# A change to a kernel

A Trainium2 kernel in raw Bass. Each change is traced through the code before it is run; then its result is given, and at the end why.

## The inputs

From the reference program:

~~~python
D_MODEL = 1024
BATCH = 1
SEQ = 1024
DEPTH = 1
DEC_BATCH = 8
DEC_SEQ = 1
PAST_LEN = 8192
PAGE_SIZE = 128
E_CONV = D_MODEL
E_POOL = D_MODEL
CONV_WIDTH = 31
CONV_BUF = CONV_WIDTH - 1
POOL_WINDOWS = (2, 4, 8, 16)
N_POOL_GROUPS = len(POOL_WINDOWS)
POOL_GROUP = E_POOL // N_POOL_GROUPS
POOL_BUF = max(POOL_WINDOWS) - 1
N_BRANCH = 2
D_IN = 3 * E_CONV + 2 * E_POOL + N_BRANCH * D_MODEL
RMS_EPS = 1e-6
LN_EPS = 1e-5
kernel_name = "conv_pool_gated_hybrid_step"
_drawn_inputs = setup_inputs
def setup_inputs(seed: int = 0) -> dict:
    key = jax.random.key(seed)
    ks = jax.random.split(key, 24)
    f32 = jnp.float32
    nrm = lambda k, s, sc: jax.random.normal(k, s, f32) * sc
    return {
        "x_prompt": nrm(ks[0], (BATCH, SEQ, D_MODEL), 1.0),
        "x_sample": nrm(ks[1], (DEC_BATCH, DEC_SEQ, D_MODEL), 1.0),
        "state_conv": nrm(ks[2], (DEPTH, DEC_BATCH, CONV_BUF, E_CONV), 1.0),
        "state_pool": nrm(ks[3], (DEPTH, DEC_BATCH, POOL_BUF, E_POOL), 1.0),
        "c_prompt": nrm(ks[4], (BATCH, D_MODEL), 1.0),
        "c_sample": nrm(ks[5], (DEC_BATCH, D_MODEL), 1.0),
        "w_ada": nrm(ks[6], (DEPTH, D_MODEL, 3 * D_MODEL), 0.5 * D_MODEL ** -0.5),
        "b_ada": nrm(ks[7], (DEPTH, 3 * D_MODEL), 0.01),
        "g_norm": 1.0 + nrm(ks[8], (DEPTH, D_MODEL), 0.02),
        "w_in": nrm(ks[9], (DEPTH, D_MODEL, D_IN), D_MODEL ** -0.5),
        "w_dw": nrm(ks[10], (DEPTH, CONV_WIDTH, E_CONV), CONV_WIDTH ** -0.5),
        "b_dw": nrm(ks[11], (DEPTH, E_CONV), 0.01),
        "ln_g": 1.0 + nrm(ks[12], (DEPTH, E_CONV), 0.02),
        "ln_b": nrm(ks[13], (DEPTH, E_CONV), 0.01),
        "w_a_out": nrm(ks[14], (DEPTH, E_CONV, D_MODEL), E_CONV ** -0.5),
        "w_grp": nrm(ks[15], (DEPTH, N_POOL_GROUPS, POOL_GROUP, POOL_GROUP), POOL_GROUP ** -0.5),
        "pool_scale": 1.0 + nrm(ks[16], (DEPTH, E_POOL), 0.1),
        "w_b_out": nrm(ks[17], (DEPTH, E_POOL, D_MODEL), E_POOL ** -0.5),
        "w_out": nrm(ks[18], (DEPTH, D_MODEL, D_MODEL), D_MODEL ** -0.5),
        "g_final": 1.0 + nrm(ks[19], (D_MODEL,), 0.02),
    }
def setup_inputs(seed=0):
    import zlib
    import numpy as np
    out = dict(_drawn_inputs(seed))
    spreads = {}
    factors = {'b_ada': 4.135,
     'g_norm': 2.839,
     'b_dw': 8.0,
     'ln_g': 8.0,
     'ln_b': 8.0,
     'pool_scale': 5.896,
     'g_final': 2.836}
    for name, (base, spread) in spreads.items():
        noise = np.random.default_rng([zlib.crc32(name.encode()), seed]).standard_normal(out[name].shape)
        drawn = base * np.exp(spread * noise) if base else spread * noise
        out[name] = __import__('jax').numpy.asarray(drawn.astype(out[name].dtype))
    for name, factor in factors.items():
        out[name] = (out[name] * factor).astype(out[name].dtype)
    return out
~~~

## The kernel

This version passes the check below. Parts that the changes do not touch are left out, as marked.

~~~python
from contextlib import ExitStack
import concourse.bass as bass
from concourse import mybir
F32 = mybir.dt.float32
F32R = mybir.dt.float32r
ACT = mybir.ActivationFunctionType
ALU = mybir.AluOpType
AX_X = mybir.AxisListType.X
P = 128
D = 1024
SEQ = 1024
NSAMP = 8
TOK = SEQ + NSAMP
CHUNKS = 3
CW = TOK // CHUNKS
KT = D // P
# ... lines 17 to 19 left out
POOL_MAX = 16
POOL_BUF = POOL_MAX - 1
DOUBLINGS = 4
NMOD = 1 + NSAMP
ADA_CHUNK = 512
ADA_BLOCKS = ADA_CHUNK // P
QUAD = 32
QUADS = P // QUAD
QCOLS = TOK // QUADS
TOKBS = 4
TOKB = CW // TOKBS
RMS_EPS = 1e-6
LN_EPS = 1e-5
HALF = TOK // 2
HALVES = (slice(0, HALF), slice(HALF, TOK))
QW = HALF // 2
KH = KT // 2
FORM_COLS = KH * P
RAW_SLOTS = 5
# ... lines 39 to 45 stand in the diff
    ("pool_in", 1), ("pool_z", 1), ("merge_b", 0), ("merge_a", 1), ("conv_z", 1), ("glu_gate", 2),
    ("glu_value", 2), ("pool_in", 2), ("pool_z", 2), ("merge_b", 1), ("conv_z", 2), ("merge_a", 2),
# ... lines 48 to 51 left out
N = len(PAIR_ORDER)
PAIR_OF = {pair: n for n, pair in enumerate(PAIR_ORDER)}
MIX_IN = {3: (0, 0), 4: (0, 1), 9: (1, 0), 10: (1, 1), 16: (2, 0), 17: (2, 1), 23: (3, 0), 24: (3, 1)}
# ... lines 55 to 62 stand in the diff
OUT_AT = {item: i for i, item in enumerate(OUT_ITEMS)}
FIRST_STRASSEN = JOB_OUT + 2
# ... lines 65 to 67 left out
def item_table():
    items = [(form, 0) for form in ("P1", "P5", "P6", "P2", "P7")]
    for n in range(1, N):
        if n in MIX_IN:
            items += [("P1", n), ("P3", n - 1), ("P4", n - 1), ("P6", n), ("MIX", n), ("P7", n), ("P2", n), ("P5", n)]
        else:
            items += [("P1", n), ("P3", n - 1), ("P6", n), ("P4", n - 1), ("P7", n), ("P5", n), ("P2", n)]
    return items + [("P4", N - 1), ("P3", N - 1)]
# ... lines 76 to 83 stand in the diff
T_OF = {"P6": 0, "P7": 1, "P5": 2, "P4": 3}
def act_output_table():
    done = {}
    for q, (form, n) in enumerate(ITEMS):
# ... lines 88 to 124 left out
    form, n = ITEMS[slot - 1]
# ... lines 126 to 128 left out
    if form in ("P5", "P3"):
# ... lines 130 to 195 left out
LAST_ORDER = [0, 2, 1]
B_HI = [0, 1, 2, 3, 8, 9, 10, 11]
B_LO = [4, 5, 6, 7, 12, 13, 14, 15]
# ... lines 199 to 205 stand in the diff
    with ExitStack() as ctx:
        base = (nc.sbuf_base + 31) // 32 * 32
        def at(name, shape, dt, offset):
            return nc.alloc_sbuf_tensor_at(name, [P] + shape, dt, offset=offset)
        ROW = TOK * 4
        zone_h = base
        zone_g = zone_h + 2 * KT * ROW
        zone_b = zone_g + 2 * KT * ROW
        zone_rest = zone_b + KT * ROW + 448
        hr = at("hr", [2 * KT, TOK], F32R, zone_h)
        hf = at("hf", [2 * KT, TOK], F32, zone_h)
        gr = at("gr", [2 * KT, TOK], F32R, zone_g)
        gf = at("gf", [2 * KT, TOK], F32, zone_g)
        bf = at("bf", [KT, TOK], F32, zone_b)
        br = at("br", [KT, TOK], F32R, zone_b)
        tr = at("tr", [4, 2, KH, HALF], F32R, zone_g)
        tf = at("tf", [4, 2, KH, HALF], F32, zone_g)
# ... lines 223 to 239 left out
        raw5 = place("raw5", [RAW_SLOTS, FORM_COLS], F32)
        w_raw = at("w_raw", [2, KT * P], F32, zone_rest)
# ... lines 242 to 244 left out
        w_hi = at("w_hi", [2, KT * P], F32R, pool_at)
        w_lo = at("w_lo", [2, KT * P], F32R, pool_at + 2 * KT * P * 4)
# ... lines 247 to 250 left out
        pool_s1 = place("pool_s1", [POOL_MAX + SEQ], F32)
# ... lines 252 to 262 left out
        ada_b = place("ada_b", [6, ADA_BLOCKS], F32)
        c_act = place("c_act", [KT, QUAD], F32)
        pick = place("pick", [NMOD], F32)
        mod = place("mod", [6, ADA_BLOCKS, NMOD], F32)
        one = place("one", [1], F32)
        eps = place("eps", [3], F32)
        ones = one[:].broadcast_to([P, P])
# ... lines 270 to 280 stand in the diff
        x_rstd = stage_hi[:, 0, 0:QCOLS]
# ... lines 282 to 284 left out
        ps8 = ctx.enter_context(nc.psum_tensor("ps8", [P, 8, 512], F32))
        ps = ps8[:, 0:6, :].rearrange("p (s c) t -> p s c t", s=2)
        aux = ps8[:, 6:8, :]
        def ps_job(s):
            return ps[:, s % 2, :, 0:CW]
        def bank_a(n):
# ... lines 291 to 296 stand in the diff
            kind = PAIR_ORDER[n][0]
# ... lines 298 to 304 left out
        def out_t(form, part, full=False):
            j = T_OF[form]
# ... lines 307 to 320 stand in the diff
            if q >= LAST:
# ... lines 322 to 335 left out
        def cols(c):
            return slice(c * CW, (c + 1) * CW)
        def sem(name):
            return ctx.enter_context(nc.semaphore(name))
# ... lines 340 to 345 left out
        raw_full = [sem("raw_full0"), sem("raw_full1")]
        first_half_loaded = [sem("first_half_loaded0"), sem("first_half_loaded1")]
        raw_loaded = [sem(f"raw_loaded{i}") for i in range(RAW_SLOTS)]
# ... lines 349 to 351 left out
        sigb_loaded = [sem(f"sigb_loaded{i}") for i in range(4)]
# ... lines 353 to 359 stand in the diff
# ... lines 360 to 382 left out
        t_summed = sem("t_summed")
        t_hi_done = sem("t_hi_done")
        t_lo_done = sem("t_lo_done")
        gate_done = sem("gate_done")
        gate_rows_ready = sem("gate_rows_ready")
        gate_turned = sem("gate_turned")
        gate_ready = sem("gate_ready")
        w_hi_done = sem("w_hi_done")
        w_lo_done = sem("w_lo_done")
        pe_done = sem("pe_done")
        act_evac = sem("act_evac")
        sum_first = [sem(f"sum_first{i}") for i in range(6)]
        sum_copied = [sem("sum_copied0"), sem("sum_copied1")]
        sum_added = [sem("sum_added0"), sem("sum_added1")]
        item_hi = sem("item_hi")
        item_lo = sem("item_lo")
        item_done = sem("item_done")
        seeded = sem("seeded")
        u2_ready = sem("u2_ready")
        u3_ready = sem("u3_ready")
        c11_out = sem("c11_out")
        c12_out = sem("c12_out")
        c21_out = sem("c21_out")
        c22_out = sem("c22_out")
# ... lines 407 to 412 left out
        dve_evac = sem("dve_evac")
# ... lines 414 to 420 left out
        b_lo_done = sem("b_lo_done")
# ... lines 422 to 426 left out
        y_var_done = sem("y_var_done")
# ... lines 428 to 432 left out
        a_lo_done = sem("a_lo_done")
        m_full = sem("m_full")
        m_hi_done = sem("m_hi_done")
        m_lo_done = sem("m_lo_done")
# ... lines 437 to 449 left out
        def _(sp):
# ... lines 451 to 544 left out
            def load_main(s):
                if s < JOB_B + 4:
# ... lines 547 to 553 stand in the diff
            for k in range(2, 4):
                sp.wait_ge(stage_free[k], 16 * len(STORES))
            sp.dma_start(hf[:, KT:KT + 2, :], t["sig_b"][:, 0:2]).then_inc(sigb_loaded[0], 16)
# ... lines 557 to 572 left out
            sp.dma_start(hf[:, 0:KT, :], t["silu_z"]).then_inc(siluz_loaded, 16)
            for s in range(JOB_B + 6, JOB_A + 2):
# ... lines 575 to 591 stand in the diff
            def load_out_item(i):
# ... lines 593 to 599 left out
                if form == "P1":
                    source = t["w_main"][tile][:, lower]
                elif form == "P2":
                    source = t["w_main"][tile][:, upper]
                elif form == "P4":
                    source = t["w_main"][tile + 1][:, upper]
                else:
# ... lines 607 to 613 stand in the diff
            sp.wait_ge(x_new_ready, 1)
# ... lines 615 to 620 left out
            load_x(5)
# ... lines 622 to 633 stand in the diff
                sp.dma_start(t["y"][:, m0:m1, columns], hf[:, KT + m0:KT + m1, columns]).then_inc(out_stored, 16)
            sp.wait_ge(out_stored, 16 * len(OUT_PARTS))
# ... lines 636 to 642 stand in the diff
            return t["w_sums"][2 * c:2 * c + 2, n].rearrange("a p c -> p a c")
# ... lines 644 to 694 left out
        def _(pe):
# ... lines 696 to 801 left out
            def block_product(q, bank, x_hi, x_lo, n_k=KH, start=False):
                wh, wl = ring(q)
                for k in range(n_k):
                    w_cols = slice(k * P, (k + 1) * P)
                    for c in range(2):
                        t_cols = slice(c * QW, (c + 1) * QW)
                        nc.tensor.matmul(bank[:, c, :], wh[:, w_cols], x_hi[:, k, t_cols], start=start and k == 0, stop=False,
                                         skip_group_check=True)
                        nc.tensor.matmul(bank[:, c, :], wh[:, w_cols], x_lo[:, k, t_cols], start=False, stop=False,
                                         skip_group_check=True)
                    for c in range(2):
                        t_cols = slice(c * QW, (c + 1) * QW)
                        last = nc.tensor.matmul(bank[:, c, :], wl[:, w_cols], x_hi[:, k, t_cols], start=False, stop=(k == n_k - 1),
                                                skip_group_check=True)
                return last
# ... lines 817 to 862 left out
            def job(s_par, hi, lo, after_k=None, before_k=None):
                for k in range(KT):
                    if before_k:
                        before_k(k)
                    last = k_step(s_par, k, slice(k * P, (k + 1) * P), hi[k], lo[k], KT)
                    if after_k:
                        after_k(k)
                last.then_inc(pe_done, 1)
# ... lines 871 to 888 left out
            def job_pairs(first, count, hi, lo):
                for s in range(first, first + count):
                    pe.wait_ge(w_lo_done, lo_count(s))
                    pe.wait_ge(dve_evac, s - 1 - JOB_B)
                    job(s % 2, hi, lo)
# ... lines 894 to 920 left out
            def single(s, hi, lo, before_k=None):
                pe.wait_ge(w_lo_done, lo_count(s))
                pe.wait_ge(dve_evac, s - 1 - JOB_B)
                job(s % 2, hi, lo, before_k=before_k)
            def gate_chunk(n):
                pe.wait_ge(gate_loaded, 16 * (n + 1))
                for k in range(KT):
                    last = modulation_product(aux[:, n, :], k, gate_raw)
                last.then_inc(gate_done, 1)
            def gate_turn(n):
# ... lines 931 to 951 stand in the diff
                if form == "P1":
                    pe.wait_ge(dve_evac, FIRST_STRASSEN - 1 + (n - OUT_A) - JOB_B)
                    block_product(OUT_SPLIT + i, bank_a(n), gr[:, 0:KH, HALVES[0]], gr[:, KT:KT + KH, HALVES[0]], start=True).then_inc(item_done, 1)
# ... lines 955 to 1020 left out
        def _(act):
            def split_hi(slot, n, loaded):
                act.wait_ge(raw_full[slot], loaded)
                nc.scalar.activation(w_hi[:, slot, 0:n], w_raw[:, slot, 0:n], ACT.Copy).then_inc(w_hi_done, 1)
# ... lines 1025 to 1089 left out
            def item_split(q):
                n = item_columns(q)
                if q < 2:
                    act.wait_ge(pe_done, 3)
                elif q < 6:
# ... lines 1095 to 1106 stand in the diff
                act.wait_ge(pe_done, s + 1)
# ... lines 1108 to 1140 left out
            def b_split_hi(e):
                if e < 6:
                    act.wait_ge(b_loaded[e], 16)
                    nc.scalar.activation(gr[:, B_HI[e], :], gf[:, B_LO[e], :], ACT.Copy).then_inc(b_hi_done, 1)
# ... lines 1145 to 1150 stand in the diff
                act.wait_ge(item_done, slot)
# ... lines 1152 to 1187 left out
                if slot in POOL_HI_AT:
                    g, x = POOL_HI_AT[slot]
                    act.wait_ge(p_ready, 2 * g + x + 1)
# ... lines 1191 to 1201 stand in the diff
                    b_split_hi(1)
# ... lines 1203 to 1205 left out
            store_tile(N - 1, 0)
# ... lines 1207 to 1213 stand in the diff
            for c in range(CHUNKS):
                act.wait_ge(mean_done, c + 1)
                nc.scalar.activation(row_mean[:, cols(c)], aux[:, c % 2, 0:CW], ACT.Copy).then_inc(mean_ready, 1)
            for e in range(KT):
                if e == 5:
                    split_for(JOB_B + 1)
# ... lines 1220 to 1225 stand in the diff
            def silu_y(e):
# ... lines 1227 to 1232 left out
            for e in range(KT):
                act.wait_ge(a_full, e + 1)
                nc.scalar.activation(br[:, e, :], full_a, ACT.Copy).then_inc(a_hi_done, 1)
                if e in (1, 3, 5):
                    split_for(JOB_B + 4 + e // 2)
# ... lines 1238 to 1251 stand in the diff
                nc.scalar.activation(square, row, ACT.Square).then_inc(x_new_squared, 1)
                act.wait_ge(x_new_squared, n + 1)
                nc.scalar.activation(row, row, ACT.Copy, scale=vecs[:, G_FINAL, m:m + 1]).then_inc(x_new_scaled, 1)
            def tile_square(n, m):
                if n >= 2:
# ... lines 1257 to 1273 stand in the diff
            out_t_hi("P7", 2)
# ... lines 1275 to 1280 left out
            item_split(OUT_SPLIT + 3)
# ... lines 1282 to 1288 stand in the diff
                    nc.scalar.activation(halves(u2_out), bank_a(n), ACT.Copy).then_inc(u2_ready, 1)
# ... lines 1290 to 1321 left out
        def _(dve):
            v = nc.vector
            links = [0]
            def link(ins):
                links[0] += 1
                ins.then_inc(dve_chain, 1)
                dve.wait_ge(dve_chain, links[0])
# ... lines 1329 to 1331 left out
            def wide(ap, n):
                return ap.unsqueeze(2).broadcast_to([P, ap.shape[1], n])
# ... lines 1334 to 1416 left out
            def item_lo_part(q):
                n = item_columns(q)
                dve.wait_ge(item_hi, q + 1)
                hi, lo = ring(q)
                v.tensor_tensor(lo[:, 0:n], raw5[:, raw_slot(q), 0:n], hi[:, 0:n].bitcast(F32), ALU.subtract).then_inc(item_lo, 1)
# ... lines 1422 to 1518 left out
            def tap(g, x):
# ... lines 1520 to 1528 left out
                ins = v.scalar_tensor_tensor(out=y, in0=conv_u[:, x, k:k + SEQ], scalar=par_all[:, g, x, k:k + 1], in1=y,
# ... lines 1530 to 1577 left out
                b_split_lo(e)
# ... lines 1579 to 1585 stand in the diff
                dve.wait_ge(pe_done, s + 1)
                dve.wait_ge(sigb_loaded[m // 2], 16)
                row = hf[:, KT + m, :]
# ... lines 1589 to 1615 left out
            for e in range(KT):
# ... lines 1617 to 1622 left out
                link(v.tensor_tensor(hr[:, e, :], full_a, br[:, e, :].bitcast(F32), ALU.subtract))
# ... lines 1624 to 1645 stand in the diff
                    w = min(CW, SEQ - c * CW)
                    last = v.scalar_tensor_tensor(out=hf[:, KT + m, c * CW:c * CW + w], in0=ps[:, (JOB_OUT + m) % 2, c, 0:w],
                                                  scalar=gate[:, 0:1], in1=x_res(m)[:, c * CW:c * CW + w], op0=ALU.mult, op1=ALU.add)
                if c1 == CHUNKS:
                    xs = hf[:, KT + m, SEQ:TOK]
                    link(v.tensor_tensor(xs, ps[:, (JOB_OUT + m) % 2, CHUNKS - 1, CW - NSAMP:CW], gate[:, 1:NMOD], ALU.mult))
# ... lines 1652 to 1658 stand in the diff
                dve.wait_ge(xres_loaded[m], 16)
# ... lines 1660 to 1672 left out
            def out_result(i):
                form, n = OUT_ITEMS[i]
                m = OUT_TILE[n]
                landed = 16 * (m // 2 + 1)
# ... lines 1677 to 1683 stand in the diff
                                           in1=halves(x_res(m)[:, first]), op0=ALU.mult, op1=ALU.add).then_inc(c11_out, 1)
# ... lines 1685 to 1752 left out
            def last_sum(c, tiles):
                for j in tiles:
                    dve.wait_ge(x_new_squared, KT - 2 + 2 * c + j + 1)
                    columns = cols(LAST_ORDER[c])
                    ins = v.tensor_tensor(sq_sum[:, columns], sq_sum[:, columns], bf[:, KT - 1 - j, columns], ALU.add)
# ... lines 1758 to 1792 left out
def kernel(**inputs):
# ... lines 1794 to 1815 left out
    ada_b = b_ada[order].reshape(6, ADA_BLOCKS, P).transpose(2, 0, 1)
# ... lines 1817 to 1844 left out
    for k, shape in outs.items():
# ... lines 1846 to 1852 stand in the diff
        return x.transpose(2, 1, 0).reshape(x.shape[2], D)
# ... lines 1854 to 1859 left out
~~~

## The check

Each version is built for the chip and then run in the instruction-level simulator with its race detector on. The run must end, and the outputs must be finite and agree with the reference within bounds. A version can fail by a data race, a semaphore race, a deadlock, NaN or inf, wrong values, a read of memory that it has not written, or a refusal by the build. The simulator fills memory that was never written with NaN and refuses most reads of bytes that still belong to an earlier tile.

## Change 1, to the kernel above

~~~diff
--- before.py
+++ after.py
@@ -39,7 +39,9 @@
 FIRST_JOBS = [("glu_gate", 0), ("glu_gate", 1), ("glu_value", 0), ("glu_value", 1)]
 JOB_B = len(FIRST_JOBS)
 JOB_A = JOB_B + KT
-JOB_OUT = JOB_A + KT
+PLAIN_A = 3
+JOB_A_LAST = JOB_A + PLAIN_A
+JOB_OUT = JOB_A_LAST + 1
 JOBS = JOB_OUT + KT
 PAIR_ORDER = [
     ("pool_in", 0), ("pool_z", 0), ("merge_a", 0), ("conv_z", 0), ("glu_gate", 1), ("glu_value", 1),
@@ -55,8 +57,13 @@
 FIRST_PAIR_BLOCK = len(FIRST_JOBS)
 MAIN_B = FIRST_PAIR_BLOCK + 2 * N
 MIX_WIDTH = 2 * P
-SUM_CHUNKS = N // 2 + 1
-OUT_A, OUT_B = N, N + 1
+SUM_CHUNKS = N // 2 + 2
+A_A, A_B, OUT_A, OUT_B = range(N, N + 4)
+A_TILE = {A_A: PLAIN_A, A_B: PLAIN_A + 2}
+A_ITEMS = [("P1", A_A), ("P1", A_B), ("P6", A_A), ("P2", A_A), ("P7", A_A), ("P5", A_A), ("P6", A_B), ("P4", A_A), ("P3", A_A),
+           ("P2", A_B), ("P7", A_B), ("P5", A_B), ("P4", A_B), ("P3", A_B)]
+A_AT = {item: i for i, item in enumerate(A_ITEMS)}
+M_ORDER = [0, 1, 2, 4, 3, 6, 5, 7]
 OUT_TILE = {OUT_A: 2, OUT_B: 4}
 OUT_ITEMS = [("P1", OUT_A), ("P1", OUT_B), ("P6", OUT_A), ("P2", OUT_A), ("P7", OUT_A), ("P5", OUT_A), ("P4", OUT_A), ("P3", OUT_A),
              ("P6", OUT_B), ("P2", OUT_B), ("P7", OUT_B), ("P5", OUT_B), ("P4", OUT_B), ("P3", OUT_B)]
@@ -76,8 +83,9 @@
 ITEMS = item_table()
 LAST = len(ITEMS)
 AT = {item: q for q, item in enumerate(ITEMS)}
-OUT_LAST = LAST + len(OUT_ITEMS)
-OUT_SPLIT = LAST + 4
+A_SPLIT = LAST + 4
+OUT_SPLIT = A_SPLIT + len(A_ITEMS)
+A_LAST = LAST + len(A_ITEMS)
 OUT_T_LO = ["P6", "P7", "P5", "P4"]
 SUM_OF = {"P5": 0, "P6": 1, "P7": 2, "P3": 3}
 SUMS_ADDED = {"P5": 32, "P7": 32, "P6": 48, "P3": 64}
@@ -199,7 +207,13 @@
 N_PAR = CONV_W + 2
 N_POOLC = DOUBLINGS + 1 + 2 * POOL_MAX
 def lo_count(s):
-    return 2 + s + 1 if s < JOB_B else s + 1
+    if s < JOB_B:
+        return 2 + s + 1
+    return s + 1 if s < JOB_A_LAST else s + 2
+def main_tile(s):
+    if s < JOB_A_LAST:
+        return MAIN_B + s - JOB_B
+    return MAIN_B + 2 * KT - 1 if s == JOB_A_LAST else MAIN_B + 2 * KT + s - JOB_OUT
 def raw_count(s):
     return 16 * (s // 2 + 1) if s < JOB_B else 16 * (s // 2)
 def build(nc, t):
@@ -270,11 +284,13 @@
         minus_gate = place("minus_gate", [2, ADA_BLOCKS], F32)
         assert cursor[0] <= nc.sbuf_usable_end, (cursor[0], nc.sbuf_usable_end)
         ada_rows = at("ada_rows", [2, ADA_CHUNK], F32, zone_h + (2 * KT - 2) * ROW)
-        gate_raw = at("gate_raw", [KT, ADA_CHUNK], F32, zone_g + 4 * ROW)
+        gate_raw = at("gate_raw", [KT, ADA_CHUNK], F32, zone_g + 12 * ROW)
         gate_rows = at("gate_rows", [ADA_CHUNK], F32, ext_at)
         out_tr = [at("out_tr_h", [2, 2, KH, HALF], F32R, zone_h), at("out_tr_b", [2, 2, KH, HALF], F32R, zone_b)]
         out_tf = [at("out_tf_h", [2, 2, KH, HALF], F32, zone_h), at("out_tf_b", [2, 2, KH, HALF], F32, zone_b)]
         u2_out, u3_out = row_mean[:, 0:HALF], row_mean[:, HALF:TOK]
+        u2_a = {A_A: u2_out, A_B: pool_s1[:, 0:HALF]}
+        u3_a = {A_A: u3_out, A_B: pool_s1[:, HALF:TOK]}
         sq_tile = pool_s1[:, 0:TOK]
         stage = [stage_lo[:, 0, :], stage_lo[:, 1, :], stage_hi[:, 0, :], stage_hi[:, 1, :]]
         sq_sum = stage_hi[:, 0, :]
@@ -291,6 +307,8 @@
             return ps8[:, n % 2 * 2:n % 2 * 2 + 2, 0:QW]
         bank_b = ps8[:, 4:6, 0:QW]
         bank_c = ps8[:, 6:8, 0:QW]
+        bank_a_of = {A_A: ps8[:, 4:6, 0:QW], A_B: ps8[:, 2:4, 0:QW]}
+        bank_b_of_a = ps8[:, 0:2, 0:QW]
         def halves(ap):
             return ap.rearrange("p (c t) -> p c t", c=2)
         def row_of(n, x):
@@ -307,14 +325,16 @@
             return (out_tf if full else out_tr)[j // 2][:, j % 2, part]
         def x_res(m):
             return stage_lo[:, m % 2, :] if m < KT - 2 else hf[:, m - (KT - 2), :]
+        def sig_a_row(m):
+            return stage[m % 4]
         def raw_slot(q):
-            return (q - OUT_SPLIT) % 4 if q >= OUT_SPLIT else q % RAW_SLOTS
+            if q >= OUT_SPLIT:
+                return (q - OUT_SPLIT) % 4
+            return (q - A_SPLIT + 2) % 4 if q >= A_SPLIT else q % RAW_SLOTS
         def raw_landed(q):
-            if q < OUT_SPLIT:
-                return 16 * (q // RAW_SLOTS + 1)
-            return 16 * (len(range(raw_slot(q), OUT_SPLIT, RAW_SLOTS)) + (q - OUT_SPLIT) // 4 + 1)
+            return 16 * sum(raw_slot(p) == raw_slot(q) for p in range(q + 1))
         def ring(q):
-            if q >= OUT_SPLIT:
+            if q >= A_SPLIT:
                 s, half = raw_slot(q) // 2, raw_slot(q) % 2
                 cols_ = slice(half * FORM_COLS, (half + 1) * FORM_COLS)
                 return w_hi[:, s, cols_], w_lo[:, s, cols_]
@@ -353,7 +373,7 @@
         y_loaded = [sem(f"y_loaded{i}") for i in range(4)]
         siluz_loaded = sem("siluz_loaded")
         eye_loaded = sem("eye_loaded")
-        siga_loaded = [sem("siga_loaded0"), sem("siga_loaded1")]
+        siga_loaded = [sem(f"siga_loaded{i}") for i in range(4)]
         xres_loaded = [sem("xres_loaded0"), sem("xres_loaded1")]
         xlast_loaded = [sem("xlast_loaded0"), sem("xlast_loaded1")]
         stage_free = [sem(f"stage_free{i}") for i in range(4)]
@@ -547,7 +567,7 @@
                     sp.wait_ge(item_lo, LAST + 4)
                 else:
                     sp.wait_ge(w_lo_done, lo_count(s - 2))
-                sp.dma_start(w_raw[:, s % 2, :], t["w_main"][MAIN_B + s - JOB_B]).then_inc(raw_full[s % 2], 16)
+                sp.dma_start(w_raw[:, s % 2, :], t["w_main"][main_tile(s)]).then_inc(raw_full[s % 2], 16)
             sp.wait_ge(item_done, LAST)
             load_main(JOB_B + 2)
             load_main(JOB_B + 3)
@@ -575,17 +595,58 @@
                 load_main(s)
             sp.wait_ge(p_ready, 2 * PAIRS)
             sp.dma_start(eye_end[:], t["eye"]).then_inc(eye_loaded, 16)
+            def load_sig_a(m):
+                sp.dma_start(sig_a_row(m), t["sig_a"][:, m]).then_inc(siga_loaded[m % 4], 16)
+            def load_a_item(i):
+                form, n = A_ITEMS[i]
+                if i < 4:
+                    sp.wait_ge(w_lo_done, lo_count(JOB_A + 1 + i // 2))
+                else:
+                    sp.wait_ge(item_lo, A_SPLIT + i - 3)
+                tile = MAIN_B + KT + A_TILE[n]
+                q = A_SPLIT + i
+                if form == "P1":
+                    source = t["w_main"][tile][:, lower]
+                elif form == "P2":
+                    source = t["w_main"][tile][:, upper]
+                elif form == "P4":
+                    source = t["w_main"][tile + 1][:, upper]
+                else:
+                    sp.wait_ge(sum_added[n // 2 % 2], 64 * (n // 4) + SUMS_ADDED[form])
+                    source = t["w_sums"][n, SUM_OF[form]]
+                sp.dma_start(raw5[:, raw_slot(q), :], source).then_inc(raw_loaded[raw_slot(q)], 16)
+            sp.wait_ge(b_lo_done, KT)
+            load_sig_a(0)
+            load_sig_a(1)
             sp.wait_ge(pe_done, JOB_A)
-            sp.dma_start(gf[:, KT:KT + 2, :], t["sig_a"][:, 0:2]).then_inc(siga_loaded[0], 16)
             sp.dma_start(gate_raw[:], t["w_ada"][4]).then_inc(gate_loaded, 16)
             load_main(JOB_A + 2)
-            sp.dma_start(gf[:, KT + 2:2 * KT, :], t["sig_a"][:, 2:KT]).then_inc(siga_loaded[1], 16)
-            load_main(JOB_A + 3)
-            load_main(JOB_A + 4)
+            sp.wait_ge(y_var_done, CHUNKS)
+            load_sig_a(2)
+            sp.wait_ge(a_lo_done, KT)
+            load_sig_a(3)
+            load_a_item(0)
+            load_a_item(1)
             sp.wait_ge(gate_done, 1)
             sp.dma_start(gate_raw[:], t["w_ada"][5]).then_inc(gate_loaded, 16)
-            for s in range(JOB_A + 5, FIRST_STRASSEN):
-                load_main(s)
+            load_a_item(2)
+            load_a_item(3)
+            sp.wait_ge(m_full, 1)
+            load_sig_a(4)
+            sp.wait_ge(m_full, 2)
+            load_sig_a(5)
+            load_a_item(4)
+            load_a_item(5)
+            sp.wait_ge(m_full, 3)
+            load_sig_a(6)
+            for i in range(6, len(A_ITEMS)):
+                load_a_item(i)
+            sp.wait_ge(item_lo, A_SPLIT + 12)
+            sp.dma_start(w_raw[:, 0, :], t["w_main"][main_tile(JOB_OUT)]).then_inc(raw_full[0], 16)
+            sp.wait_ge(m_full, M_ORDER.index(3) + 1)
+            load_sig_a(7)
+            sp.wait_ge(item_lo, A_SPLIT + 14)
+            sp.dma_start(w_raw[:, 1, :], t["w_main"][main_tile(JOB_A_LAST)]).then_inc(raw_full[1], 16)
             def load_x(m):
                 landed = xres_loaded if m < KT - 2 else xlast_loaded
                 sp.dma_start(x_res(m), t["x_t"][:, m]).then_inc(landed[m % 2], 16)
@@ -607,7 +668,10 @@
                     sp.wait_ge(sum_added[n // 2 % 2], 64 * (n // 4) + SUMS_ADDED[form])
                     source = t["w_sums"][n, SUM_OF[form]]
                 sp.dma_start(raw5[:, raw_slot(q), :], source).then_inc(raw_loaded[raw_slot(q)], 16)
+            sp.wait_ge(m_full, M_ORDER.index(4) + 1)
             load_x(0)
+            load_main(JOB_OUT + 1)
+            sp.wait_ge(m_full, M_ORDER.index(5) + 1)
             load_x(1)
             for i in range(4):
                 load_out_item(i)
@@ -622,12 +686,12 @@
             sp.wait_ge(x_new_ready, 4)
             load_x(4)
             sp.wait_ge(item_lo, OUT_SPLIT + 12)
-            sp.dma_start(w_raw[:, 1, :], t["w_main"][MAIN_B + JOBS - 1 - JOB_B]).then_inc(raw_full[1], 16)
-            sp.wait_ge(item_done, LAST + OUT_AT["P6", OUT_B] + 1)
+            sp.dma_start(w_raw[:, 1, :], t["w_main"][main_tile(JOBS - 1)]).then_inc(raw_full[1], 16)
+            sp.wait_ge(item_done, A_LAST + OUT_AT["P6", OUT_B] + 1)
             load_x(6)
             load_x(7)
             sp.wait_ge(item_lo, OUT_SPLIT + 14)
-            sp.dma_start(w_raw[:, 0, :], t["w_main"][MAIN_B + JOBS - 2 - JOB_B]).then_inc(raw_full[0], 16)
+            sp.dma_start(w_raw[:, 0, :], t["w_main"][main_tile(JOBS - 2)]).then_inc(raw_full[0], 16)
             for n, (c, m0, m1) in enumerate(OUT_PARTS):
                 sp.wait_ge(y_out_ready, n + 1)
                 columns = cols(LAST_ORDER[c])
@@ -636,7 +700,10 @@
             sp.wait_ge(conv_state_stored, 32 * PAIRS)
             sp.wait_ge(pool_state_stored, 32 * PAIRS)
         def sum_inputs(c):
-            first = FIRST_PAIR_BLOCK + 4 * c if c < N // 2 else MAIN_B + 2 * KT + OUT_TILE[OUT_A]
+            if c < N // 2:
+                first = FIRST_PAIR_BLOCK + 4 * c
+            else:
+                first = MAIN_B + KT + A_TILE[A_A] if c == A_A // 2 else MAIN_B + 2 * KT + OUT_TILE[OUT_A]
             tiles0, tiles1 = (t["w_main"][first + x:first + 4:2].rearrange("a p c -> p a c") for x in range(2))
             return tiles0[:, :, 0:FORM_COLS], tiles0[:, :, FORM_COLS:], tiles1[:, :, 0:FORM_COLS], tiles1[:, :, FORM_COLS:]
         def sum_output(c, n):
@@ -931,21 +998,64 @@
                 pe.wait_ge(gate_rows_ready, n + 1)
                 modulation_turn(aux[:, n, :], gate_rows).then_inc(gate_turned, 1)
             single(JOB_A, a_hi, a_lo, before_k=lambda k: pe.wait_ge(a_lo_done, k + 1))
-            job_pairs(JOB_A + 1, 2, a_hi, a_lo)
             gate_chunk(0)
-            single(JOB_A + 3, a_hi, a_lo)
+            single(JOB_A + 1, a_hi, a_lo)
             gate_turn(0)
             gate_chunk(1)
-            single(JOB_A + 4, a_hi, a_lo)
+            single(JOB_A + 2, a_hi, a_lo)
             gate_turn(1)
-            single(JOB_A + 5, a_hi, a_lo)
-            job_pairs(JOB_A + 6, 2, a_hi, a_lo)
+            def a_t_product(i, form, n, bank, start=False):
+                j = T_OF[form]
+                if n == A_A:
+                    pe.wait_ge(t_lo_done, 4 + OUT_T_LO.index(form) + 1)
+                block_product(A_SPLIT + i, bank, tr[:, j, 0], tr[:, j, 1], start=start).then_inc(item_done, 1)
+            for i, (form, n) in enumerate(A_ITEMS):
+                pe.wait_ge(item_lo, A_SPLIT + i + 1)
+                if form == "P1":
+                    pe.wait_ge(dve_evac, JOB_A + 2 + (n - A_A) - JOB_B)
+                    block_product(A_SPLIT + i, bank_a_of[n], br[:, 0:KH, HALVES[0]], hr[:, 0:KH, HALVES[0]], start=True).then_inc(item_done, 1)
+                if form == "P2":
+                    pe.wait_ge(seeded, n + 1)
+                    block_product(A_SPLIT + i, bank_b_of_a, br[:, KH:KT, HALVES[0]], hr[:, KH:KT, HALVES[0]]).then_inc(item_done, 1)
+                if form == "P3":
+                    pe.wait_ge(c22_out, n + 1)
+                    block_product(A_SPLIT + i, bank_c, br[:, KH:KT, HALVES[1]], hr[:, KH:KT, HALVES[1]]).then_inc(item_done, 1)
+                if form == "P6":
+                    pe.wait_ge(seeded, n + 1)
+                    a_t_product(i, form, n, bank_a_of[n])
+                if form == "P7":
+                    pe.wait_ge(u2_ready, n + 1)
+                    a_t_product(i, form, n, bank_a_of[n])
+                if form == "P4":
+                    pe.wait_ge(u3_ready, n + 1)
+                    a_t_product(i, form, n, bank_a_of[n])
+                if form == "P5":
+                    pe.wait_ge(c12_out, n)
+                    pe.wait_ge(gate_ready, 2)
+                    a_t_product(i, form, n, bank_c, start=True)
+            def last_a(k):
+                if k in (0, KH):
+                    pe.wait_ge(w_lo_done, lo_count(JOB_A_LAST) - 1 + k // KH)
+            pe.wait_ge(c21_out, A_B + 1)
+            job(JOB_A_LAST % 2, a_hi, a_lo, before_k=last_a)
             m_hi, m_lo = [gr[:, k, :] for k in range(KT)], [gr[:, KT + k, :] for k in range(KT)]
-            single(JOB_OUT, m_hi, m_lo, before_k=lambda k: pe.wait_ge(m_lo_done, k + 1))
+            pe.wait_ge(w_lo_done, lo_count(JOB_OUT))
+            pe.wait_ge(c11_out, A_B + 1)
+            for i, k in enumerate(M_ORDER):
+                pe.wait_ge(m_lo_done, i + 1)
+                w_cols = slice(k * P, (k + 1) * P)
+                for c in range(CHUNKS):
+                    out = ps[:, JOB_OUT % 2, c, 0:CW]
+                    nc.tensor.matmul(out, w_hi[:, JOB_OUT % 2, w_cols], m_hi[k][:, cols(c)], start=(i == 0), stop=False)
+                    nc.tensor.matmul(out, w_hi[:, JOB_OUT % 2, w_cols], m_lo[k][:, cols(c)], start=False, stop=False)
+                for c in range(CHUNKS):
+                    last = nc.tensor.matmul(ps[:, JOB_OUT % 2, c, 0:CW], w_lo[:, JOB_OUT % 2, w_cols], m_hi[k][:, cols(c)],
+                                            start=False, stop=(i == KT - 1))
+            last.then_inc(pe_done, 1)
             single(JOB_OUT + 1, m_hi, m_lo)
             def out_t_product(i, bank, form, n, start=False):
                 if n == OUT_A:
-                    pe.wait_ge(t_lo_done, 4 + OUT_T_LO.index(form) + 1)
+                    pe.wait_ge(t_lo_done, 8 + OUT_T_LO.index(form) + 1)
                 block_product(OUT_SPLIT + i, bank, out_t(form, 0), out_t(form, 1), start=start).then_inc(item_done, 1)
             for i, (form, n) in enumerate(OUT_ITEMS):
                 pe.wait_ge(item_lo, OUT_SPLIT + i + 1)
@@ -1095,12 +1205,16 @@
                     act.wait_ge(pe_done, 4)
                 elif q < LAST:
                     act.wait_ge(item_done, q - 3)
+                elif q < A_SPLIT:
+                    act.wait_ge(item_done, AT["MIX", max(MIX_IN)] + 1)
+                elif q < A_SPLIT + 4:
+                    act.wait_ge(pe_done, JOB_A + 2 + (q - A_SPLIT) // 2)
                 elif q < OUT_SPLIT:
-                    act.wait_ge(item_done, AT["MIX", max(MIX_IN)] + 1)
+                    act.wait_ge(item_done, LAST + q - A_SPLIT - 3)
                 elif q < OUT_SPLIT + 4:
                     act.wait_ge(pe_done, JOB_OUT + (q - OUT_SPLIT) // 2 + 1)
                 else:
-                    act.wait_ge(item_done, LAST + q - OUT_SPLIT - 3)
+                    act.wait_ge(item_done, A_LAST + q - OUT_SPLIT - 3)
                 act.wait_ge(raw_loaded[raw_slot(q)], raw_landed(q))
                 nc.scalar.activation(ring(q)[0][:, 0:n], raw5[:, raw_slot(q), 0:n], ACT.Copy).then_inc(item_hi, 1)
             for s in range(2):
@@ -1145,6 +1259,10 @@
                 else:
                     act.wait_ge(mix_out, 2 * PAIRS)
                     nc.scalar.activation(gr[:, B_HI[e], :], stage_lo[:, e - 6, :], ACT.Copy).then_inc(b_hi_done, 1)
+            def first_sums(c):
+                a21 = sum_inputs(c)[2]
+                act.dma_start(sum_output(c, 0), a21).then_inc(sum_first[(c - 2) % 6], 16)
+                act.dma_start(sum_output(c, 2), a21).then_inc(sum_first[(c - 2) % 6], 16)
             for slot in range(1, LAST + 1):
                 form, n = ITEMS[slot - 1]
                 kind = PAIR_ORDER[n][0]
@@ -1191,11 +1309,8 @@
                     nc.scalar.activation(pool_p[:, x, :], sig[:, x, :], ACT.Copy).then_inc(p_hi_done, 1)
                 if slot in TAP0_AT:
                     tap0(*TAP0_AT[slot])
-                if form == "P1" and n % 2 == 0 and n // 2 + 2 < SUM_CHUNKS:
-                    c = n // 2 + 2
-                    a21 = sum_inputs(c)[2]
-                    act.dma_start(sum_output(c, 0), a21).then_inc(sum_first[(c - 2) % 6], 16)
-                    act.dma_start(sum_output(c, 2), a21).then_inc(sum_first[(c - 2) % 6], 16)
+                if form == "P1" and n % 2 == 0 and n // 2 + 2 < SUM_CHUNKS - 1:
+                    first_sums(n // 2 + 2)
                 if slot == LAST - 2:
                     b_split_hi(0)
                 if slot == LAST - 1:
@@ -1207,7 +1322,7 @@
             for e in range(3, KT):
                 b_split_hi(e)
             def split_for(s):
-                if s + 2 < FIRST_STRASSEN:
+                if s + 2 < JOB_A_LAST:
                     act.wait_ge(pe_done, s + 1)
                     split_hi(s % 2, KT * P, raw_count(s + 2))
             split_for(JOB_B)
@@ -1220,6 +1335,7 @@
                 act.wait_ge(y_centred, e + 1)
                 nc.scalar.activation(hf[:, e, :], bf[:, e, :], ACT.Square).then_inc(y_squared, 1)
             split_for(JOB_B + 2)
+            first_sums(SUM_CHUNKS - 1)
             for c in range(CHUNKS):
                 act.wait_ge(y_var_done, c + 1)
                 nc.scalar.activation(row_rstd[:, cols(c)], aux[:, c % 2, 0:CW], ACT.Sqrt, bias=eps[:, 1:2]).then_inc(y_std_ready, 1)
@@ -1238,14 +1354,67 @@
                 if e + 2 < KT:
                     silu_y(e + 2)
             split_for(JOB_B + 7)
-            for m in range(KT):
-                if m in (3, 4):
-                    n = m - 3
-                    act.wait_ge(gate_done, n + 1)
-                    nc.scalar.activation(gate_rows[:], aux[:, n, :], ACT.Copy).then_inc(gate_rows_ready, 1)
-                split_for(JOB_A + m)
-                act.wait_ge(m_full, m + 1)
+            def gate_out(n):
+                act.wait_ge(gate_done, n + 1)
+                nc.scalar.activation(gate_rows[:], aux[:, n, :], ACT.Copy).then_inc(gate_rows_ready, 1)
+            def a_t_hi(form, count):
+                act.wait_ge(t_summed, 4 + count)
+                nc.scalar.activation(tr[:, T_OF[form], 0], tf[:, T_OF[form], 1], ACT.Copy).then_inc(t_hi_done, 1)
+            def a_seed(n):
+                act.wait_ge(item_done, LAST + A_AT["P1", n] + 1)
+                if n == A_A:
+                    act.wait_ge(dve_evac, JOB_A + PLAIN_A - JOB_B)
+                else:
+                    act.wait_ge(c11_out, n)
+                nc.scalar.activation(bank_b_of_a, bank_a_of[n], ACT.Copy).then_inc(seeded, 1)
+            def m_split_hi(m):
+                act.wait_ge(m_full, M_ORDER.index(m) + 1)
+                act.wait_ge(item_done, LAST + A_AT["P6" if m < KH else "P7", A_B] + 1)
                 nc.scalar.activation(gr[:, m, :], hf[:, KT + m, :], ACT.Copy).then_inc(m_hi_done, 1)
+            def late_split(s, n, items):
+                act.wait_ge(item_done, LAST + items)
+                act.wait_ge(raw_full[s % 2], raw_count(s))
+                nc.scalar.activation(w_hi[:, s % 2, n], w_raw[:, s % 2, n], ACT.Copy).then_inc(w_hi_done, 1)
+            a_t_hi("P5", 1)
+            split_for(JOB_A)
+            gate_out(0)
+            a_t_hi("P6", 2)
+            item_split(A_SPLIT)
+            item_split(A_SPLIT + 1)
+            gate_out(1)
+            item_split(A_SPLIT + 2)
+            item_split(A_SPLIT + 3)
+            a_t_hi("P7", 3)
+            for i, (form, n) in enumerate(A_ITEMS):
+                act.wait_ge(item_done, LAST + i + 1)
+                if (form, n) == ("P1", A_A):
+                    a_seed(A_A)
+                if form == "P6":
+                    nc.scalar.activation(halves(u2_a[n]), bank_a_of[n], ACT.Copy).then_inc(u2_ready, 1)
+                if form == "P7":
+                    nc.scalar.activation(halves(u3_a[n]), bank_a_of[n], ACT.Copy).then_inc(u3_ready, 1)
+                if (form, n) == ("P2", A_A):
+                    a_seed(A_B)
+                if i + 4 < len(A_ITEMS):
+                    item_split(A_SPLIT + i + 4)
+                if i == 0:
+                    a_t_hi("P4", 4)
+                if (form, n) == ("P2", A_B):
+                    for m in range(PLAIN_A):
+                        m_split_hi(m)
+                if (form, n) == ("P5", A_B):
+                    m_split_hi(4)
+                    m_split_hi(3)
+                if (form, n) == ("P4", A_B):
+                    late_split(JOB_A_LAST, slice(0, FORM_COLS), 13)
+                if (form, n) == ("P3", A_B):
+                    late_split(JOB_A_LAST, slice(FORM_COLS, KT * P), 14)
+            late_split(JOB_OUT, slice(0, KT * P), 12)
+            m_split_hi(6)
+            m_split_hi(5)
+            m_split_hi(7)
+            act.wait_ge(pe_done, JOB_OUT)
+            split_hi((JOB_OUT + 1) % 2, KT * P, raw_count(JOB_OUT + 1))
             def final_square(n, m, t0, t1, square):
                 row = hf[:, KT + m, t0:t1]
                 act.wait_ge(x_new_ready, n + 1)
@@ -1257,17 +1426,17 @@
                     act.wait_ge(x_new_added, n - 1)
                 final_square(n, m, 0, TOK, sq_tile if n else sq_sum)
             def out_t_hi(form, count):
-                act.wait_ge(t_summed, 4 + count)
+                act.wait_ge(t_summed, 8 + count)
                 nc.scalar.activation(out_t(form, 0), out_t(form, 1, full=True), ACT.Copy).then_inc(t_hi_done, 1)
             def out_seed(n):
-                act.wait_ge(item_done, LAST + OUT_AT["P1", n] + 1)
+                act.wait_ge(item_done, A_LAST + OUT_AT["P1", n] + 1)
                 if n == OUT_A:
                     act.wait_ge(dve_evac, FIRST_STRASSEN - JOB_B)
                 else:
                     act.wait_ge(c11_out, n)
                 nc.scalar.activation(bank_b, bank_a(n), ACT.Copy).then_inc(seeded, 1)
             def last_hi(slot, n, items):
-                act.wait_ge(item_done, LAST + items)
+                act.wait_ge(item_done, A_LAST + items)
                 act.wait_ge(raw_full[slot], raw_count(FIRST_STRASSEN + slot))
                 nc.scalar.activation(w_hi[:, slot, n], w_raw[:, slot, n], ACT.Copy).then_inc(w_hi_done, 1)
             out_t_hi("P5", 1)
@@ -1282,7 +1451,7 @@
             out_seed(OUT_A)
             tile_square(1, 1)
             for i, (form, n) in enumerate(OUT_ITEMS):
-                act.wait_ge(item_done, LAST + i + 1)
+                act.wait_ge(item_done, A_LAST + i + 1)
                 if form == "P6":
                     if n == OUT_B:
                         act.wait_ge(c12_out, n)
@@ -1579,7 +1748,7 @@
             row_add(0)
             row_add(1)
             def split_for(s):
-                if s + 2 < FIRST_STRASSEN:
+                if s + 2 < JOB_A_LAST:
                     split_lo(s % 2, KT * P, lo_count(s + 2))
             def merge_b(m):
                 s = JOB_B + m
@@ -1624,22 +1793,109 @@
                 dve.sem_inc(a_lo_done, 1)
             merge_b(7)
             split_for(JOB_B + 7)
-            for m in range(KT):
-                s = JOB_A + m
+            def merge_a(m, s):
                 dve.wait_ge(pe_done, s + 1)
-                dve.wait_ge(siga_loaded[min(m // 2, 1)], 16)
-                t_row, m_row = gf[:, KT + m, :], hf[:, KT + m, :]
+                dve.wait_ge(siga_loaded[m % 4], 16 * (m // 4 + 1))
+                t_row, m_row = sig_a_row(m), hf[:, KT + m, :]
                 v.tensor_tensor(by_chunk(t_row), ps_job(s), by_chunk(t_row), ALU.mult).then_inc(dve_evac, 1)
                 dve.wait_ge(dve_evac, s + 1 - JOB_B)
                 v.tensor_tensor(m_row, t_row, m_row, ALU.add).then_inc(m_full, 1)
-                split_for(s)
-                dve.wait_ge(m_hi_done, m + 1)
-                v.tensor_tensor(gr[:, KT + m, :], m_row, gr[:, m, :].bitcast(F32), ALU.subtract).then_inc(m_lo_done, 1)
-                if m in (4, 5):
-                    n = m - 4
-                    dve.wait_ge(gate_turned, n + 1)
-                    v.tensor_tensor(mod[:, 4 + n, :, :], aux[:, n, 0:ADA_BLOCKS * NMOD].rearrange("p (j n) -> p j n", j=ADA_BLOCKS),
-                                    wide(ada_b[:, 4 + n, :], NMOD), ALU.add).then_inc(gate_ready, 1)
+            def m_split_lo(m):
+                i = M_ORDER.index(m)
+                dve.wait_ge(m_hi_done, i + 1)
+                dve.wait_ge(item_done, LAST + A_AT["P5" if m < KH else "P4", A_B] + 1)
+                v.tensor_tensor(gr[:, KT + m, :], hf[:, KT + m, :], gr[:, m, :].bitcast(F32), ALU.subtract).then_inc(m_lo_done, 1)
+            def gate_modulation(n):
+                dve.wait_ge(gate_turned, n + 1)
+                v.tensor_tensor(mod[:, 4 + n, :, :], aux[:, n, 0:ADA_BLOCKS * NMOD].rearrange("p (j n) -> p j n", j=ADA_BLOCKS),
+                                wide(ada_b[:, 4 + n, :], NMOD), ALU.add).then_inc(gate_ready, 1)
+            def a_t_lo(form, count):
+                dve.wait_ge(t_hi_done, 4 + count)
+                j = T_OF[form]
+                v.tensor_tensor(tr[:, j, 1], tf[:, j, 1], tr[:, j, 0].bitcast(F32), ALU.subtract).then_inc(t_lo_done, 1)
+            def late_lo(s, n, count):
+                dve.wait_ge(w_hi_done, count)
+                v.tensor_tensor(w_lo[:, s % 2, n], w_raw[:, s % 2, n], w_hi[:, s % 2, n].bitcast(F32), ALU.subtract).then_inc(w_lo_done, 1)
+            def a_result(i):
+                form, n = A_ITEMS[i]
+                m = A_TILE[n]
+                first, second = HALVES
+                if form not in ("P2", "P5", "P4", "P3"):
+                    return
+                dve.wait_ge(item_done, LAST + i + 1)
+                if form == "P2":
+                    dve.wait_ge(siga_loaded[m % 4], 16 * (m // 4 + 1))
+                    row = sig_a_row(m)[:, first]
+                    v.tensor_tensor(halves(row), bank_b_of_a, halves(row), ALU.mult).then_inc(c11_out, 1)
+                if form == "P5":
+                    dve.wait_ge(u3_ready, n + 1)
+                    v.scalar_tensor_tensor(out=halves(u3_a[n]), in0=bank_c, scalar=-1.0, in1=halves(u3_a[n]),
+                                           op0=ALU.mult, op1=ALU.subtract).then_inc(c22_out, 1)
+                    dve.wait_ge(c22_out, n + 1)
+                    dve.wait_ge(siga_loaded[(m + 1) % 4], 16 * ((m + 1) // 4 + 1))
+                    row = sig_a_row(m + 1)[:, second]
+                    link(v.tensor_tensor(row, u3_a[n], row, ALU.mult))
+                if form == "P4":
+                    row = sig_a_row(m + 1)
+                    v.scalar_tensor_tensor(out=halves(row[:, first]), in0=bank_a_of[n], scalar=-1.0, in1=halves(row[:, first]),
+                                           op0=ALU.mult, op1=ALU.mult).then_inc(c21_out, 1)
+                    if n == A_B:
+                        late_lo(JOB_A_LAST, slice(0, FORM_COLS), lo_count(JOB_A_LAST) - 1)
+                    dve.wait_ge(c21_out, n + 1)
+                    v.tensor_tensor(hf[:, KT + m + 1, :], row, hf[:, KT + m + 1, :], ALU.add).then_inc(m_full, 1)
+                if form == "P3":
+                    dve.wait_ge(u2_ready, n + 1)
+                    v.tensor_tensor(halves(u2_a[n]), bank_c, halves(u2_a[n]), ALU.add).then_inc(c12_out, 1)
+                    dve.wait_ge(c12_out, n + 1)
+                    row = sig_a_row(m)
+                    link(v.tensor_tensor(row[:, second], u2_a[n], row[:, second], ALU.mult))
+                    dve.wait_ge(c11_out, n + 1)
+                    v.tensor_tensor(hf[:, KT + m, :], row, hf[:, KT + m, :], ALU.add).then_inc(m_full, 1)
+            at1, at2, at3, at4 = (tf[:, T_OF[form], 1] for form in ("P5", "P6", "P7", "P4"))
+            full12, full22 = tf[:, T_OF["P7"], 0], tf[:, T_OF["P7"], 1]
+            lower_k, upper_k = slice(0, KH), slice(KH, KT)
+            first, second = HALVES
+            link(v.tensor_tensor(full12, bf[:, lower_k, second], hf[:, lower_k, second], ALU.add))
+            link(v.tensor_tensor(at1, bf[:, lower_k, first], full12, ALU.subtract))
+            link(v.tensor_tensor(at1, at1, hf[:, lower_k, first], ALU.add))
+            dve.sem_inc(t_summed, 1)
+            merge_a(0, JOB_A)
+            split_for(JOB_A)
+            link(v.tensor_tensor(full22, bf[:, upper_k, second], hf[:, upper_k, second], ALU.add))
+            link(v.scalar_tensor_tensor(out=at2, in0=at1, scalar=-1.0, in1=full22, op0=ALU.mult, op1=ALU.subtract))
+            dve.sem_inc(t_summed, 1)
+            merge_a(1, JOB_A + 1)
+            item_lo_part(A_SPLIT)
+            item_lo_part(A_SPLIT + 1)
+            dve.wait_ge(gate_done, 2)
+            link(v.scalar_tensor_tensor(out=at4, in0=at2, scalar=-1.0, in1=bf[:, upper_k, first], op0=ALU.mult, op1=ALU.subtract))
+            link(v.tensor_tensor(at3, full22, full12, ALU.subtract))
+            dve.sem_inc(t_summed, 1)
+            a_t_lo("P6", 2)
+            merge_a(2, JOB_A + 2)
+            item_lo_part(A_SPLIT + 2)
+            item_lo_part(A_SPLIT + 3)
+            for n in range(2):
+                gate_modulation(n)
+            a_t_lo("P7", 3)
+            a_t_lo("P5", 1)
+            link(v.tensor_tensor(at4, at4, hf[:, upper_k, first], ALU.subtract))
+            dve.sem_inc(t_summed, 1)
+            for i in range(len(A_ITEMS)):
+                a_result(i)
+                if i + 4 < len(A_ITEMS):
+                    item_lo_part(A_SPLIT + i + 4)
+                if i == 1:
+                    a_t_lo("P4", 4)
+            late_lo(JOB_A_LAST, slice(FORM_COLS, KT * P), lo_count(JOB_A_LAST))
+            for m in range(PLAIN_A):
+                m_split_lo(m)
+            late_lo(JOB_OUT, slice(0, KT * P), lo_count(JOB_OUT))
+            for m in M_ORDER[PLAIN_A:-1]:
+                m_split_lo(m)
+            merge_a(KT - 1, JOB_A_LAST)
+            m_split_lo(KT - 1)
+            late_lo(JOB_OUT + 1, slice(0, KT * P), lo_count(JOB_OUT + 1))
             def new_x(m, c0, c1):
                 gate = mod[:, 4 + m // 4, m % 4, :]
                 for c in range(c0, c1):
@@ -1652,7 +1908,7 @@
                     last = v.tensor_tensor(xs, xs, x_res(m)[:, SEQ:TOK], ALU.add)
                 return last
             def out_t_lo(form, count):
-                dve.wait_ge(t_hi_done, 4 + count)
+                dve.wait_ge(t_hi_done, 8 + count)
                 v.tensor_tensor(out_t(form, 1), out_t(form, 1, full=True), out_t(form, 0).bitcast(F32), ALU.subtract).then_inc(t_lo_done, 1)
             def plain_x(m):
                 dve.wait_ge(pe_done, JOB_OUT + m + 1)
@@ -1677,7 +1933,7 @@
                 first, second = HALVES
                 if form not in ("P2", "P5", "P4", "P3"):
                     return
-                dve.wait_ge(item_done, LAST + i + 1)
+                dve.wait_ge(item_done, A_LAST + i + 1)
                 if form == "P2":
                     dve.wait_ge(xres_loaded[0], landed)
                     v.scalar_tensor_tensor(out=halves(hf[:, KT + m, first]), in0=bank_b, scalar=mod[:, 4 + m // 4, m % 4, 0:1],
@@ -1846,7 +2102,7 @@
         t[k] = nc.dram_tensor(k, shape, F32, kind="ExternalOutput").ap()
     for k in ("y_conv", "sig_a", "sig_b", "silu_z", "b"):
         t[k] = nc.dram_tensor(k, [P, KT, TOK], F32, kind="Internal").ap()
-    t["w_sums"] = nc.dram_tensor("w_sums", [N + 2, 4, P, FORM_COLS], F32, kind="Internal").ap()
+    t["w_sums"] = nc.dram_tensor("w_sums", [N + 4, 4, P, FORM_COLS], F32, kind="Internal").ap()
     build(nc, t)
     r = run_bass_kernel_spmd(nc, [sent], core_ids=[0]).results[0]
     def rows(x):
~~~

### Trace

1. The diff, in order.
   - Constants: PLAIN_A=3, JOB_A_LAST=15, JOB_OUT=16, so FIRST_STRASSEN=18. SUM_CHUNKS grows by one, and pair numbers A_A, A_B are put before OUT_A, OUT_B. A_ITEMS has 14 entries; M_ORDER and the new splits follow.
   - lo_count and main_tile: new numbering of main jobs.
   - Buffers: gate_raw moves to zone_g row 12; u2_a and u3_a use row_mean and pool_s1; new bank_a_of and bank_b_of_a; sig_a rows go into the four stage rows; raw_slot, raw_landed and ring change.
   - SP: four siga_loaded semaphores, A item loads, late w_raw loads, x loads behind m_full.
   - PE: three plain A jobs, 14 A products, job 15, then job 16 in M_ORDER.
   - ACT and DVE: T operands, seeds, results, late splits, m splits; the output phase rebased to A_LAST and 8+count.
   - w_sums becomes N+4.

2. Numbering. Seven kinds in four pairs, less the two pairs of FIRST_JOBS, give N=26. So A_A=26, A_B=27, OUT_A=28, OUT_B=29. `sum_added[n // 2 % 2]` at 26 is semaphore 1 with base 64*6, and chunk 13 is the seventh odd chunk. At 28 it is semaphore 0 with base 448, the eighth even chunk. w_sums reaches index 29 of 30. ITEMS has 5+175+8+2=190 entries, so A_SPLIT=194, OUT_SPLIT=208, A_LAST=204.

3. Do the weight counts agree? w_lo_done is 15 after job 14. The late halves of job 15 make 16 and 17, job 16 makes 18, job 17 makes 19. lo_count(15)=17, lo_count(16)=18, lo_count(17)=19. last_a waits for 16 at k=0 and 17 at k=4. raw_count gives slot 0: 112 for job 14, 128 for job 16; slot 1: 112 for job 15, 128 for job 17, then 144 each for the last loads. The load order matches.

4. Raw slots. A item 0 gets slot 2, item 1 slot 3, item 2 slot 0; items 10 and 11 get 0 and 1, items 12 and 13 get 2 and 3. If w_raw lies over slots 0 to 3, item 0 needs job 13's split: `lo_count(JOB_A + 1 + i // 2)` is 14. Items 2 and 3 wait for 15. w_raw[0] is loaded at item_lo A_SPLIT+12, w_raw[1] at +14. Each wait covers the last reader.

5. Ring. Items 0,1 split after pe_done 14 (job 13, slot 1), items 2,3 after 15, item i later after item_done LAST+i-3, which is item i-4. late_split of job 15 takes slot 2 after item 12 and slot 3 after item 13; job 16 takes slots 0,1 after item 11. All closed.

6. PSUM. Job 13 holds banks 3-5, job 14 banks 0-2. P1 of A_A writes 4,5 after dve_evac 10; P1 of A_B writes 2,3 after 11; the seed into 0,1 waits for 11. The second seed waits `c11_out, n`=27, the read of bank_b. Is the seed kept by P2? Job 14 wrote 344 columns of banks 0 and 1, covering 258, and nothing has cleared the bits since. The Trainium skill's PSUM page says a matmul without first_mm adds onto engine-written data where the bit is set. Closed. Job 15 takes 3-5 after c21_out 28; job 16 takes 0-2 after c11_out 28. P5 takes 6,7 after gate_ready 2 and c12_out; P3 waits for c22_out.

7. Algebra. at1=B11-B12, at2=B12-B11-B22, at3=B22-B12, at4=B22-B12+B11-B21. The c21 line negates bank_a, so the sums must be A11+A21+A22 for P6 and A11+A21 for P7. Then -P5-U3 expands to A21B12+A22B22, and U2+P5+P3 gives A11B12+A12B22 with P3's sum A11+A12+A21+A22. All four blocks are consistent with additive sums beginning from a21.

8. T storage. Each form holds four rows of zone_g: P6 0-3, P7 4-7, P5 8-11, P4 12-15. gate_raw lies in P4's rows; `dve.wait_ge(gate_done, 2)` precedes the write of at4. at2 is read for at4 before a_t_lo("P6") rewrites it, and full12 is finished before t_summed 7 lets ACT write P7's high part. t_lo_done order P6, P7, P5, P4 matches OUT_T_LO.

9. m splits. Rows 0-3 wait for P6 of A_B, rows 4-7 for P7, low rows 8-11 for P5, rows 12-15 for P4. m_full comes as 0,1,2, then P4 gives 4, P3 gives 3, then 6, 5, 7: exactly M_ORDER. PE waits i+1 in the same order.

10. Stage rows. sig_a tiles 4,5,6 reload stages 0,1,2 after m_full 1,2,3; tile 7 reloads stage 3 after 5, when tile 3 is merged. x 0 waits for 4, x 1 for 7. siga_loaded targets are 16 then 32 per semaphore, the second load ordered behind the first use. Initial loads wait for b_lo_done 8, y_var_done 3 and a_lo_done 8; the other readers of stage rows are in omitted lines.

11. Is there a cycle? DVE before merge_a(2) needs gate_done 2, which needs the second gate load. SP issues it after items 0 and 1, which need only w_lo_done 14 and chunk sums. PE chunk 1 needs gate_rows from ACT, which needs pe_done 13. At item 12 ACT waits for raw_full[1]=112; SP needs item_lo 208 and m_full 5, both reached by DVE by a_result(9). DVE then waits for w_hi_done 16, already on its way. Tile 7's merge waits for pe_done 16; job 15 needs only counts 16, 17 and c21_out. The loop does not close on itself.

12. gate_rows is rewritten by gate_out(1) after gate_done 2; chunk 1 follows turn 0 on PE, whose matmuls complete in order. Output T operands in zone_h and zone_b come after merge_a(7), which has waited for job 15.

13. first_sums(14) moves after the LayerNorm squares. Its semaphore index 0 repeats chunks 2 and 8, whose sums were consumed by items long finished. The GpSimd side is omitted.

14. Weighing: the riskiest new access is the reuse of stage rows and pool_s1, closed as far as printed by the m_full, y_var_done and a_lo_done waits. The counts, banks and sign chain all agree, and nothing printed leads to a failure. The forecast is that the check is met, with residual risk in the omitted lines.

Verdict before the run: it passes the check (chance of passing: 82 in 100).

### Result

The version read memory that it had not written, or went out of bounds.

~~~text
RuntimeError: Attempt to read data for sbuf tensor bf_53 (id: 10) accessed memory that's potentially conflicting with
  - br_54 (line 223, 
~~~

## Trying a fix

The message, cut after "line 223,", says a read through `bf` met bytes that `br` holds. Both are laid over `zone_b`. The ACT loop writes each high row with `nc.scalar.activation(br[:, e, :], full_a, ACT.Copy)`, and DVE writes the low row into `hr`. Only then do the change's T sums run, and `full12`, the first, reads `bf[:, lower_k, second]`. The values are the right ones, but the name is not the one that wrote them. `at1`, `full22` and the first `at4` line read `bf` likewise; `hf` rows 0 to 7, last written as `hr`, are read in four sums. A repair must read through the writers, as the kernel does with `br[:, e, :].bitcast(F32)`. Copying into `bf` or `hf` would overwrite operands that PE still needs.

~~~diff
--- before.py
+++ after.py
@@ -1856,11 +1856,11 @@
             lower_k, upper_k = slice(0, KH), slice(KH, KT)
             first, second = HALVES
-            link(v.tensor_tensor(full12, bf[:, lower_k, second], hf[:, lower_k, second], ALU.add))
-            link(v.tensor_tensor(at1, bf[:, lower_k, first], full12, ALU.subtract))
-            link(v.tensor_tensor(at1, at1, hf[:, lower_k, first], ALU.add))
+            link(v.tensor_tensor(full12, br[:, lower_k, second].bitcast(F32), hr[:, lower_k, second].bitcast(F32), ALU.add))
+            link(v.tensor_tensor(at1, br[:, lower_k, first].bitcast(F32), full12, ALU.subtract))
+            link(v.tensor_tensor(at1, at1, hr[:, lower_k, first].bitcast(F32), ALU.add))
             dve.sem_inc(t_summed, 1)
             merge_a(0, JOB_A)
             split_for(JOB_A)
-            link(v.tensor_tensor(full22, bf[:, upper_k, second], hf[:, upper_k, second], ALU.add))
+            link(v.tensor_tensor(full22, br[:, upper_k, second].bitcast(F32), hr[:, upper_k, second].bitcast(F32), ALU.add))
             link(v.scalar_tensor_tensor(out=at2, in0=at1, scalar=-1.0, in1=full22, op0=ALU.mult, op1=ALU.subtract))
             dve.sem_inc(t_summed, 1)
@@ -1869,5 +1869,5 @@
             item_lo_part(A_SPLIT + 1)
             dve.wait_ge(gate_done, 2)
-            link(v.scalar_tensor_tensor(out=at4, in0=at2, scalar=-1.0, in1=bf[:, upper_k, first], op0=ALU.mult, op1=ALU.subtract))
+            link(v.scalar_tensor_tensor(out=at4, in0=at2, scalar=-1.0, in1=br[:, upper_k, first].bitcast(F32), op0=ALU.mult, op1=ALU.subtract))
             link(v.tensor_tensor(at3, full22, full12, ALU.subtract))
             dve.sem_inc(t_summed, 1)
@@ -1880,5 +1880,5 @@
             a_t_lo("P7", 3)
             a_t_lo("P5", 1)
-            link(v.tensor_tensor(at4, at4, hf[:, upper_k, first], ALU.subtract))
+            link(v.tensor_tensor(at4, at4, hr[:, upper_k, first].bitcast(F32), ALU.subtract))
             dve.sem_inc(t_summed, 1)
             for i in range(len(A_ITEMS)):
~~~

All eight reads of the split operand now go through `br` and `hr`, the tensors that wrote those bytes, so the refusal should go. Bytes, shapes, counts and waits are unchanged. A bitcast of a strided slice is used here, though the element size stays at four bytes. The larger risk is a second fault in the new product phase, which had not run before the message; its counts and bank order agree on recount. Chance of passing: 77 in 100.

The patched version passed the check.

The run confirms that the eight renamed reads remove the refusal and that nothing hidden behind it fails the check; the patched version was not run on a chip. The patch only satisfies the checker: the program reads the same bytes in the same order as before. It adds no wait and gives up no overlap or part of the change. The `br` and `hr` renames were not tested apart.

## Why change 1 failed

The rule comes from the check and its message: in most reads, bytes last written through one tensor may not be read through another tensor laid over them. Before the change, the DVE split kept to it by reading `br[:, e, :].bitcast(F32)`.

On a chip the old form would read the same bits under the same waits, and with these waits the patched version passed the race detector.

The trace in hindsight. No step visited the operands `bf[:, lower_k, second]`, `hf[:, lower_k, second]` or the later `upper_k` reads. Step 7 checked the signs of at1 to at4, and step 8 checked their destination rows in zone_g. Both took it as given that the sources could be read under those names. Step 14, "nothing printed leads to a failure", was therefore false.

The printed lines were enough: the two `at` lines put `bf` and `br` at one offset, and the section on the check says that most such reads are refused. Step 14 also ranked the reuse of stage rows and pool_s1 as the riskiest access, which is not where the run failed. Step 11 was wrong on a detail that did not decide the run: items 0 and 1 are both `P1`, for which `load_a_item` waits for no chunk sum. The counts in steps 2 to 5 stand on a recount, and the patched version passed with them unchanged.

To carry over. When a change adds a read of bytes that more than one tensor covers, find the last write to those bytes and check that the read uses that tensor's name, with a bitcast if the dtype differs. Matching addresses and closed waits do not settle it for this checker.
